# A change to a kernel

A Trainium2 kernel in raw Bass. Each change is traced through the code before it is run; then its result is given, and at the end why.

## The inputs

From the reference program:

~~~python
D_MODEL = 1024
BATCH = 1
SEQ = 256
DEPTH = 2
HEAD_DIM = 64
A_HEADS = 8
B_HEADS = 4
C_HEADS = 4
A_WIDTH = A_HEADS * HEAD_DIM
B_WIDTH = B_HEADS * HEAD_DIM
C_WIDTH = C_HEADS * HEAD_DIM
MIX_WIDTH = A_WIDTH + B_WIDTH + C_WIDTH
MOBA_BLOCK = 256
MOBA_TOPK = 3
MOBA_QCHUNK = 128
RET_CHUNK = 256
MLSTM_CHUNK = 128
PAD_MULT = 256
CONV_K = 4
RMS_EPS = 1e-6
HEAD_NORM_EPS = 1e-5
ROPE_BASE = 10000.0
SPLIT_SIZES = [A_WIDTH] * 4 + [B_WIDTH] * 4 + [C_WIDTH] * 5 + [C_HEADS, C_HEADS]
N_IN = sum(SPLIT_SIZES)
DEPTH_2 = 1
GRID_W = 64
D_MIX = D_MODEL
N_Q_HEADS = 8
N_KV_HEADS = 2
GQA_GROUP = N_Q_HEADS // N_KV_HEADS
ATTN_W = N_Q_HEADS * HEAD_DIM
KV_W = N_KV_HEADS * HEAD_DIM
LRU_W = D_MIX - ATTN_W
LRU_BLOCKS = 8
LRU_BW = LRU_W // LRU_BLOCKS
LRU_C = 8.0
CONV_W = 4
CONV_PAD_L = 2
ROPE_THETA = 10000.0
ROPE_HALF = HEAD_DIM // 2
Q_BLOCK = 128
N_EXPERTS = 32
TOP_K = 4
D_FF = D_MODEL
SWIGLU_ALPHA = 1.702
SWIGLU_LIMIT = 7.0
MOE_BLOCK = 256
NORM_EPS = 1e-5
def setup_inputs(seed=0):
    out = dict(first_inputs(seed))
    for name, value in second_inputs(seed + 1).items():
        if name != "x":
            out[name + "_2"] = value
    return out
def setup_inputs(seed=0):
    import zlib
    import numpy as np
    out = dict(_drawn_inputs(seed))
    spreads = {}
    factors = {'b_gate_2': 8.0, 'b_up_2': 24.172, 'b_down_2': 8.0}
    for name, (base, spread) in spreads.items():
        noise = np.random.default_rng([zlib.crc32(name.encode()), seed]).standard_normal(out[name].shape)
        drawn = base * np.exp(spread * noise) if base else spread * noise
        out[name] = __import__('jax').numpy.asarray(drawn.astype(out[name].dtype))
    for name, factor in factors.items():
        out[name] = (out[name] * factor).astype(out[name].dtype)
    return out
~~~

## The kernel

This version passes the check below. Parts that the changes do not touch are left out, as marked.

~~~python
from contextlib import ExitStack
import numpy as np
import concourse.bass as bass
from concourse import mybir
F32 = mybir.dt.float32
I32 = mybir.dt.int32
U32 = mybir.dt.uint32
ALU = mybir.AluOpType
ACT = mybir.ActivationFunctionType
AX = mybir.AxisListType.X
P = 128
D = 1024
S = 256
TC = S // P
KC = D // P
HD = 64
DEPTH = 2
# ... lines 18 to 21 left out
E = 32
TOPK = 4
T = 32
# ... lines 25 to 36 left out
BLOCK2_TURNS = 6
GATE_UP_LOADS = [(w, h) for h in range(2) for w in ("w_gate_2", "w_up_2")]
DOWN_LOADS = [("w_down_2", h) for h in range(2)]
EXPERT_TURNS = len(GATE_UP_LOADS) + len(DOWN_LOADS)
TR_L, PJ_L, SC_L = 16, 18, 27
ARG_L, RES_L, POW_L = 8, 10, 4
# ... lines 43 to 48 stand in the diff
BIAS_ROUND = 4
MAX_BLOCKS = 64
PACK_DOWNS, PACK_COUNT = 64, 512
TABLE = MAX_BLOCKS + S // T
FIRST_EXPERTS = 2
N_ROWS1 = 28
# ... lines 55 to 71 left out
def shape_constants():
# ... lines 73 to 108 left out
    t["iota64"] = np.tile(np.arange(TABLE, dtype=f), (P, 1))
# ... lines 110 to 122 left out
def build(nc, ins, out):
    consts_at = ins["consts_at"]
    ctx = ExitStack()
    with ctx:
        def sb(name, shape, dt=F32):
            return ctx.enter_context(nc.sbuf_tensor(name, shape, dt))
        def sem(name):
            return ctx.enter_context(nc.semaphore(name))
        ring = sb("ring", [P, SLOTS + 2, SLOT])
# ... lines 132 to 136 left out
        const = sb("const", [P, ins["consts"].shape[1]])
        def K(name):
            a, n = consts_at[name]
            return const[:, a:a + n]
        ident, ones = K("ident"), K("ones")
        x_mem = sb("x_mem", [P, TC * D + 6 * CAUSAL + 8 * S + C_HEADS * CAUSAL])
        x_mem5, mem34 = x_mem[:, 0:TC * D + 6 * CAUSAL], x_mem[:, TC * D + 6 * CAUSAL:]
        x = x_mem5[:, 0:TC * D].rearrange("p (c d) -> p c d", c=TC)
        xn = sb("xn", [P, TC, D])
        hT = before(1, 0, (KC, S))
        yT = hT
        rows = sb("rows", [P, P])
        cols_all = sb("cols_all", [P, P])
        gb_all = sb("gb_all", [C_HEADS, DEPTH, 2])
        hw_all = before(1, 3072, (DEPTH, 2, 256))
        roww = sb("roww", [P, D])
        qkw = sb("qkw", [P, 2, HD])
        brout = sb("brout", [P, E])
        small = sb("small", [P, 256])
        wr = sb("wr", [P, KC, E])
        mem1 = sb("mem1", [P, 8 * S])
        mem2 = sb("mem2", [P, 4 * 260])
# ... lines 159 to 162 left out
        vC = sb("vC", [P, TC, C_HEADS, HD + 1])
        cg = sb("cg", [P, TC, 264])
# ... lines 165 to 199 left out
        ao = four(xn_flat[:, 4 * S:8 * S])
        sqL, sqA = gate[1][1], sq2
        neg2, sum2, half_b = small[:, 80:88], small[:, 88:96], small[:, 192:208]
        def score_banks(pair):
            return PJ[0:2] if pair == 1 else SC
        SCORES_ARG, ONE_MINUS_ARG = (5, 6, 8, 9), (7, 10)
# ... lines 206 to 212 stand in the diff
        hid_at = sb("hid_at", [P, MAX_BLOCKS], I32)
        at = [0]
        def piece(*shape):
            n = int(np.prod(shape))
# ... lines 217 to 224 stand in the diff
        of_expert = piece(TABLE)[0:2 * E, :]
        blocks_of, block_0, block_1, slot_0, mine = (piece(1)[0:2 * E, :] for _ in range(5))
        n_total = sb("n_total", [P, 1], I32)
        in_use = vC[:, :, :, :].rearrange("p c h d -> p (c h d)")
        quarter = [slice(T * q, T * (q + 1)) for q in range(Q)]
# ... lines 230 to 236 stand in the diff
        gates_down = const[2 * E:3 * E, free_at + D:free_at + D + S]
        xs_sb, xT, hT_sb, y_sb = (mem1[:, QD * i:QD * (i + 1)] for i in range(4))
        h_sb, g_sb = (mem1[0:2 * T, 512 * i:512 * (i + 1)] for i in (2, 3))
        hT_all = x_mem[:, SLOT:SLOT + HIDDEN * QD]
        u_sb, tanh_g = (const[0:2 * T, free_at + D + 512 * i:free_at + D + 512 * (i + 1)] for i in range(2))
        flat = lambda a: a[:, :, :].rearrange("p c n -> p (c n)")
        selg = flat(cg)[:, 0:TC * P].rearrange("p (c n) -> p c n", c=TC)
        gT = flat(cg)[:, TC * P:TC * P + S]
        sel = in_use[:, 0:TC * T].rearrange("p (c n) -> p c n", c=TC)
        bsel = in_use[0:2 * E, TC * T:TC * T + T]
        lower, spot_terms, key_row = (in_use[0:2 * E, 128 + E * i:128 + E * (i + 1)] for i in range(3))
        spread, at_spot, earlier = (in_use[0:E, 128 + E * i:128 + E * (i + 1)] for i in range(3, 6))
        over_of = in_use[0:2 * E, 128 + 6 * E:128 + 6 * E + S // T]
        key_col, rank, spot = (in_use[0:2 * E, 128 + 6 * E + S // T + i:129 + 6 * E + S // T + i] for i in range(3))
        weight_slot = [ring[:, n, :] for n in range(8)] + [x_mem5[:, 0:SLOT]]
        assert len(weight_slot) == RING
        bank = [ctx.enter_context(nc.psum_tensor(f"bank{i}", [P, 512], F32)) for i in range(8)]
        PJ, TR, SC = bank[0:4], bank[4:6], bank[6:8]
# ... lines 255 to 259 left out
        x_in, consts_in = [sem(f"x_in{c}") for c in range(TC)], sem("consts_in")
        rows_in = sem("rows_in")
        ident_in = sem("ident_in")
        params_in, roww_in = sem("params_in"), sem("roww_in")
        w_in_slot = [sem(f"w_in_slot{i}") for i in range(SLOTS + 2)]
        expert_in = [sem(f"expert_in{i}") for i in range(RING)]
        half_used, down_used = sem("half_used"), sem("down_used")
        banks_clear = sem("banks_clear")
        load_begun = sem("load_begun")
        x_ready, xh_ready, sq_ready = sem("x_ready"), sem("xh_ready"), sem("sq_ready")
        xn_ready = sem("xn_ready")
        xw_ready = sem("xw_ready")
        tr_ready, tr_used = sem("tr_ready"), sem("tr_used")
        pj_ready, pj_used = sem("pj_ready"), sem("pj_used")
        sc_ready, sc_used = sem("sc_ready"), sem("sc_used")
        out_ready = sem("out_ready")
        act_arg, act_res = sem("act_arg"), sem("act_res")
        pow_arg, pow_res = sem("pow_arg"), sem("pow_res")
        probs_ready = sem("probs_ready")
        decay_ready, decay_squared = sem("decay_ready"), sem("decay_squared")
        qkC_ready, rotB_ready = sem("qkC_ready"), sem("rotB_ready")
        yC_ready, yB_ready = sem("yC_ready"), sem("yB_ready")
        fills = sem("fills")
        dve_step = sem("dve_step")
        xc_ready, lru_w_in, lru_w_zero = sem("xc_ready"), sem("lru_w_in"), sem("lru_w_zero")
        qk_ready, lru_ready, y2_ready = sem("qk_ready"), sem("lru_ready"), sem("y2_ready")
        bias_in, bdown_in, wr_in = sem("bias_in"), sem("bdown_in"), sem("wr_in")
        mask_ready, gates_ready, count_ready = sem("mask_ready"), sem("gates_ready"), sem("count_ready")
        tables_ready, first_ready = sem("tables_ready"), sem("first_ready")
        x_used, bias_added, counts_0 = sem("x_used"), sem("bias_added"), sem("counts_0")
        spread_ready, at_spot_ready, earlier_ready = sem("spread_ready"), sem("at_spot_ready"), sem("earlier_ready")
# ... lines 291 to 296 stand in the diff
        class Steps:
            def __init__(self, eng, s, base=0):
                self.eng, self.s, self.base, self.n = eng, s, base, 0
            def go(self, i):
                i.then_inc(self.s, 1)
                self.n += 1
            def wait(self):
                self.eng.wait_ge(self.s, self.base + self.n)
            def do(self, i):
                self.go(i)
                self.wait()
# ... lines 308 to 331 left out
        def _(sp):
# ... lines 333 to 339 left out
            def slot_free(turn, l):
# ... lines 341 to 346 left out
                sp.sem_inc(load_begun, 1)
# ... lines 348 to 391 left out
            for n in range(RING):
                free_before_experts(n)
                sp.sem_inc(load_begun, 1)
                e, at = load_of(n)
                load_turn(slice(e, e + 1), at, n)
            def reload(one, first_n, turns):
                through, expert = {}, {}
                for n in range(first_n, first_n + turns):
                    e, at = load_of(n)
                    if e not in through:
                        through[e] = sp.value_load(n_through[0:1, one(e)], min_val=1, max_val=MAX_BLOCKS - 1)
# ... lines 403 to 410 left out
                    sp.sem_inc(load_begun, 1)
# ... lines 412 to 432 left out
        def _(pool):
# ... lines 434 to 467 left out
            pool.memset(y_sb, 0.0).then_inc(zeroed, 1)
            pool.memset(gT, 0.0).then_inc(zeroed, 1)
            pool.memset(h_sb, 0.0).then_inc(zeroed, 1)
# ... lines 471 to 478 left out
            blocks = pool.value_load(n_total[0:1, 0:1], min_val=E, max_val=MAX_BLOCKS - 1)
# ... lines 480 to 483 left out
        def _(act):
# ... lines 485 to 494 left out
            for l in range(DEPTH):
# ... lines 496 to 556 left out
                for c in range(2):
                    b = unit(12 + c)[:, :].rearrange("p (c s) -> p c s", c=2)
                    A(agT[:, 2 * c:2 * c + 2, :], b, ACT.Copy)
                    used(A(eg[:, 2 * c:2 * c + 2, :], b, ACT.Tanh, scale=0.5))
                softmax_exp(2)
                for c in range(2):
                    b = unit(14 + c)
                    used(A(rawB[:, 2 * c:2 * c + 2, :], b[:, :].rearrange("p (c s) -> p c s", c=2), ACT.Copy))
                softmax_exp(3)
                for c in range(TC):
                    b = unit(16 + c)
                    A(vgB[:, c, :], b[:, :], ACT.Copy)
# ... lines 569 to 598 left out
            for c in range(TC):
                b = unit2(c)
                A(qk[:, c, 8:10, :], b[:, 0:P].rearrange("p (g d) -> p g d", d=HD), ACT.Copy)
                used2(A(v2[:, c, :], b[:, P:2 * P], ACT.Copy))
            for c in range(2):
                b = unit2(2 + c)
                used2(A(lraw[:, 2 * c:2 * c + 2, 2:2 + S], b[:, :].rearrange("p (c s) -> p c s", c=2), ACT.Copy))
            for c in range(TC):
                b = unit2(4 + c)
                used2(A(qk[:, c, 0:8, :].rearrange("p (j g) d -> p g j d", g=2),
                        b[:, :].rearrange("p (g j d) -> p g j d", g=2, d=HD), ACT.Copy))
            for d in range(2):
                for g in range(2):
                    for h in range(2):
                        b = unit2(6 + 4 * d + 2 * g + h)
                        for j in range(2):
                            c = 2 * h + j
                            i = A(gate[d][g][:, c, :], b[:, S * j:S * (j + 1)], ACT.Tanh, scale=0.5,
                                  bias=half_b[:, 8 * g + 4 * d + c:8 * g + 4 * d + c + 1])
# ... lines 618 to 623 left out
            def exponentials(pair):
                act.wait_ge(act_arg, DEPTH * ARG_L + SCORES_ARG[pair])
                for j in range(2):
                    for c in range(TC):
                        n = 2 * j + c
                        i = A(p2[:, 2 * (pair % 2) + j, S * c:S * (c + 1)], score_banks(pair)[j][:, S * c:S * (c + 1)], ACT.Exp,
                              scale=SCALE, bias=neg2[:, 4 * (pair % 2) + n:4 * (pair % 2) + n + 1],
# ... lines 631 to 654 left out
            for q in range(Q):
                w2 = roww[quarter[q], :].rearrange("k (h p b c) -> k h b p c", h=2, b=2, c=2)[:, q // 2, q % 2, :, :]
                A(w2q[quarter[q], :].rearrange("k (p c) -> k p c", c=2), w2, ACT.Copy).then_inc(w2q_ready, 1)
            for c in range(TC):
# ... lines 659 to 661 left out
                if c == 0:
                    act.wait_ge(rows0_turned, 1)
                    A(hT[:, 0:4, 0:P], PJ[0][:, :].rearrange("p (k s) -> p k s", k=4), ACT.Copy).then_inc(hT0_ready, 1)
            A(expL[:, 0, 0:1], ones[:, 0:1], ACT.Exp).then_inc(exp_ready, 1)
            act.wait_ge(pow_res, DEPTH * POW_L + 5)
            for c in range(TC):
                i = A(xn[:, c, :], x[:, c, :], ACT.Copy, scale=small[:, 32 + c:33 + c])
            i.then_inc(xn_ready, 1)
            act.wait_ge(exp_ready, 1)
            arg2()
            for c in range(TC):
# ... lines 673 to 680 stand in the diff
                act.wait_ge(ex["ht"], j + 1)
                A(hT_all[:, bass.ds(at, QD)], src, ACT.Copy).then_inc(ex["ht_out"], 1)
            def gate_up(j):
                act.wait_ge(ex["g"], j + 1)
                act.wait_ge(ex["h"], j + 1)
                A(u_sb, UB[2 * T:4 * T, :], ACT.Copy).then_inc(ex["uc"], 1)
                act.wait_ge(ex["ht"], j + 1)
                A(xT, XTB, ACT.Copy).then_inc(ex["xt_out"], 1)
# ... lines 689 to 691 left out
            blocks = act.value_load(n_total[0:1, 0:1], min_val=E, max_val=MAX_BLOCKS - 1)
            with act.Fori(0, blocks) as j:
                gate_up(j)
            turned_hidden(blocks, LAST_HTB)
# ... lines 696 to 704 left out
            for h in range(2):
                part = slice(512 * h, 512 * (h + 1))
                i = A(xn[:, 0, part], xn[:, 0, part], ACT.Copy, scale=small[:, 32:33])
# ... lines 708 to 711 left out
        def _(pe):
# ... lines 713 to 732 left out
            pe.sem_inc(pj_ready, PJ_0)
            pe.sem_inc(out_ready, OUT_0)
# ... lines 735 to 737 left out
            tp(TR[1][:, 0:n], rows[0:n, :], ident[0:n, 0:n]).then_inc(tr_ready, 1)
            def turn_chunk(banks, c):
                for n in range(2):
# ... lines 741 to 743 left out
                    i.then_inc(tr_ready, 1)
            for l in range(DEPTH):
# ... lines 746 to 749 left out
                def tr(u):
                    pe.wait_ge(tr_used, l * TR_L + max(u, 1))
                    return TR[u % 2]
# ... lines 753 to 774 left out
                def a_turn(pair):
                    pe.wait_ge(probs_ready, l * 4 + (pair + 1))
                    for h in (2 * pair, 2 * pair + 1):
# ... lines 778 to 780 left out
                        i.then_inc(tr_ready, 1)
                def a_out(pair):
                    b = sc([14, 17, 24, 25][pair])
                    pe.wait_ge(tr_used, l * TR_L + [9, 11, 13, 16][pair])
# ... lines 785 to 793 left out
                pe.wait_ge(tr_used, l * TR_L + 3)
# ... lines 795 to 801 left out
                pe.wait_ge(tr_used, l * TR_L + 5)
# ... lines 803 to 810 left out
                i.then_inc(tr_ready, 1)
# ... lines 812 to 827 left out
                i.then_inc(tr_ready, 1)
# ... lines 829 to 888 left out
                i.then_inc(tr_ready, 1)
# ... lines 890 to 899 left out
                pe.wait_ge(tr_used, l * TR_L + 14)
# ... lines 901 to 921 left out
                i.then_inc(tr_ready, 1)
                if l == DEPTH - 1:
                    pe.wait_ge(params_in, 16 * N_PARAM_LOADS)
                    pe.wait_ge(tr_used, DEPTH * TR_L)
                    tp(TR[0][:, 0:N_ROWS], rows[0:N_ROWS, :], ident[0:N_ROWS, 0:N_ROWS]).then_inc(tr_ready, 1)
                out_rows(3, agT[:, 3, :])
                pe.wait_ge(tr_used, l * TR_L + 17)
# ... lines 929 to 935 left out
            def tr2(u=0):
                pe.wait_ge(tr_used, tr_n[0] - 1)
                tr_n[0] += 1
                return TR[tr_n[0] % 2]
# ... lines 940 to 953 left out
            pe.wait_ge(tr_used, tr_n[0])
# ... lines 955 to 961 left out
            pe.wait_ge(tr_used, tr_n[0])
# ... lines 963 to 987 left out
            for chunks in ((4,), (0, 1), (2, 3)):
# ... lines 989 to 992 left out
                i.then_inc(tr_ready, 1)
            pe.wait_ge(tr_used, tr_n[0])
# ... lines 995 to 997 left out
            def turn2(pair):
                pe.wait_ge(probs_ready, DEPTH * 4 + pair + 1)
                for j in range(2):
# ... lines 1001 to 1005 left out
                    i.then_inc(tr_ready, 1)
            def out2(pair):
                pe.wait_ge(tr_used, tr_n[0])
# ... lines 1009 to 1014 left out
                i.then_inc(tr_ready, 1)
            w = [slot_cols(4, 512), slot_cols(5, 512)]
            def attn_rows(ks, first, chunks=range(TC)):
                pe.wait_ge(y2_ready, 1 if first else 2)
# ... lines 1019 to 1057 left out
            square_sums(1, sqL).then_inc(tr_ready, 1)
            lru_rows(1)
            lru_rows(2)
            pe.wait_ge(tr_used, tr_n[0])
# ... lines 1062 to 1095 left out
            def biases():
                for q in range(Q):
                    of = slice(E * (q // 2), E * (q // 2 + 1))
                    i = mm(gate_up_bank(q), bsel[of, :], bias[of, 512 * (q % 2):512 * (q % 2 + 1)], start=True, stop=False,
                           skip_group_check=True)
                i.then_inc(ex["bias"], 1)
            def add_up(turn):
                for q in range(Q):
                    c = (q + turn) % 2
                    half = slice(QD * (q % 2), QD * (q % 2 + 1))
# ... lines 1106 to 1108 left out
            def turn_rows(c):
                pe.wait_ge(x_ready, 2 * DEPTH + 5 + c)
                for n in range(2):
                    if c:
                        b = tr2()
# ... lines 1114 to 1118 left out
                    i.then_inc(tr_ready if (c, n) != (0, 0) else rows0_turned, 1)
# ... lines 1120 to 1137 left out
            pe.wait_ge(tr_used, first_turned)
            route(0)
            pe.wait_ge(tr_used, tr_n[0])
# ... lines 1141 to 1148 left out
            pe.wait_ge(mask_ready, 1)
            before = K("tri")
            counts, totals = PJ[0], PJ[1]
            mm(counts[:, 0:E], before, mask[:, 0, :], start=True, stop=True)
            mm(counts[:, E:2 * E], ones, mask[:, 0, :], start=True, stop=False, skip_group_check=True)
            mm(counts[:, E:2 * E], before, mask[:, 1, :], start=False, stop=True, skip_group_check=True).then_inc(out_ready, 1)
            mm(totals[:, 0:E], ones, mask[:, 0, :], start=True, stop=False, skip_group_check=True)
            mm(totals[:, 0:E], ones, mask[:, 1, :], start=False, stop=True, skip_group_check=True)
            for m in range(2):
                for c in range(TC):
                    i = mm(totals[E * m:E * (m + 1), E:E + 1], mask[:, c, :], ones[:, 0:1], start=(c == 0),
# ... lines 1160 to 1165 left out
            b = tr2()
            for c in range(TC):
                i = tp(b[0:E, P * c:P * (c + 1)], gates[:, c, :], ident)
            i.then_inc(tr_ready, 1)
            pe.wait_ge(spread_ready, 1)
            b = tr2()
            mm(b[0:2 * E, 0:E], ones[0:E, 0:2 * E], spread, start=True, stop=True).then_inc(tr_ready, 1)
            pe.wait_ge(ex["xs_out"], 1)
            turn_tokens2(UB, xs_sb).then_inc(ex["xt"], 1)
            pe.wait_ge(first_ready, 1)
            pe.wait_ge(earlier_ready, 1)
            b = tr2()
            for m in range(2):
                i = mm(b[E * m:E * (m + 1), 0:1], earlier, blocks_of[0:E, :], start=True, stop=True, skip_group_check=True)
            i.then_inc(tr_ready, 1)
            b = tr2()
            for c in range(TC):
                tp(b[0:E, P * c:P * (c + 1)], place[:, c, :], ident)
            pe.wait_ge(at_spot_ready, 1)
            mm(b[0:1, S:S + E], blocks_of[0:E, :], at_spot, start=True, stop=True, skip_group_check=True)
            mm(b[0:1, S + E:S + 2 * E], K("expert_no")[0:E, :], at_spot, start=True, stop=True,
               skip_group_check=True).then_inc(tr_ready, 1)
            pe.wait_ge(bias_in, 32)
# ... lines 1189 to 1195 stand in the diff
                    o = TABLE * (2 * n + c)
                    i = mm(b[:, o:o + TABLE], src[:, P * c:P * (c + 1)], of_expert[0:E, :], start=True, stop=True,
# ... lines 1198 to 1206 stand in the diff
                return i
            def gate_up(downs, j, weights):
                pe.wait_ge(ex["xt_out"], j + 1)
                gate_up_product(weights(0), weights(1), 0, range(4)).then_inc(half_used, 1)
                pe.wait_ge(ex["sel"], j + 2)
                pe.wait_ge(ex["gt_out"], downs + 1)
# ... lines 1213 to 1223 left out
                pe.sem_inc(banks_clear, 1)
                biases()
            def down(last, j, weights):
# ... lines 1227 to 1233 left out
                pe.sem_inc(banks_clear, 1)
# ... lines 1235 to 1242 left out
            def table(t, one, low, high):
                return pe.value_load(t[0:1, one], min_val=low, max_val=high)
# ... lines 1245 to 1247 left out
            def gate_up_then_down(e, one, at, rounds):
# ... lines 1249 to 1251 left out
                count = (of_e >> 9) + 1
                weights = lambda t: arrived_load(4 + EXPERT_TURNS * at + t, rounds)
                first = before_e + downs
                with pe.Fori(0, count) as b:
                    gate_up(before_e, first + b, weights)
                with pe.Fori(0, downs) as b:
                    down(first + count, before_e + b, weights)
                return first, count
            static = lambda e: slice(e, e + 1)
            with pe.Fori(0, expert_0) as b:
# ... lines 1262 to 1270 left out
            pe.sem_inc(banks_clear, 1)
# ... lines 1272 to 1280 left out
            for at in range(rest):
                last, count = gate_up_then_down(rounds * RING_EXPERTS + at + 1, static, at, rounds)
            blocks = last + count
            pe.wait_ge(ex["bias"], blocks + 1)
            pe.wait_ge(ex["xt_out"], blocks + 1)
            pe.wait_ge(ex["ht_out"], blocks + 1)
            pe.wait_ge(ex["h"], blocks + 1)
            pe.sem_inc(banks_clear, 1)
            turn_hidden(LAST_HTB).then_inc(ex["ht"], 1)
            with pe.Fori(0, count) as b:
                down(blocks, last + b, lambda t: arrived_load(E * EXPERT_TURNS - EXPERT_TURNS + t))
            pe.wait_ge(ex["y_out"], blocks + 1)
            pe.wait_ge(ex["gt_out"], blocks + 1)
            add_up(0).then_inc(ex["sum"], 1)
            pe.wait_ge(ex["sum"], blocks + 1)
            add_up(1).then_inc(ex["out"], 1)
        @block.vector
        def _(v):
            tt, ts, stt = v.tensor_tensor, v.tensor_scalar, v.scalar_tensor_tensor
            def bc(a, n):
                return a.unsqueeze(2).to_broadcast([a.shape[0], a.shape[1], n])
            for c in range(TC):
                v.wait_ge(x_in[c], 16)
                v.sem_inc(x_ready, 1)
            st = Steps(v, dve_step)
            n_sq, n_pow, n_tr = [0], [0], [1]
# ... lines 1307 to 1310 left out
            def tr2():
                n_tr[0] += 1
                v.wait_ge(tr_ready, n_tr[0])
                return TR[n_tr[0] % 2]
            def tr2_done(i):
                i.then_inc(tr_used, 1)
            def mean_square(c):
                n_sq[0] += 1
                v.wait_ge(sq_ready, n_sq[0])
                stt(out=small[:, c:c + 1], in0=small[:, 64 + 2 * c:65 + 2 * c], scalar=RMS_EPS,
# ... lines 1321 to 1332 left out
            v.wait_ge(tr_ready, 1)
            v.tensor_copy(cols_all[:, 0:DEPTH * N_ROWS1], TR[1][:, 0:DEPTH * N_ROWS1]).then_inc(tr_used, 1)
# ... lines 1335 to 1337 left out
            v.wait_ge(tr_used, 1)
# ... lines 1339 to 1341 left out
            for l in range(DEPTH):
# ... lines 1343 to 1346 left out
                def tr(u):
                    v.wait_ge(tr_ready, l * TR_L + (u + 2))
                    return TR[u % 2]
                def tr_done(i):
                    i.then_inc(tr_used, 1)
# ... lines 1352 to 1379 left out
                v.wait_ge(tr_used, l * TR_L + 6)
# ... lines 1381 to 1387 left out
                for j in range(4):
# ... lines 1389 to 1399 left out
                    if j < 3:
                        st.wait()
# ... lines 1402 to 1420 left out
                v.wait_ge(tr_used, l * TR_L + 7)
# ... lines 1422 to 1433 left out
                blocks = wC.rearrange("p h (j n) -> p h j n", j=3)[:, :, 0:3:2, :]
# ... lines 1435 to 1443 left out
                def a_softmax(pair):
# ... lines 1445 to 1453 left out
                    st.wait()
# ... lines 1455 to 1481 left out
                st.wait()
# ... lines 1483 to 1563 left out
            def mean_squares(c):
# ... lines 1565 to 1570 left out
                stt(out=argw, in0=arg, scalar=NORM_EPS, in1=argw, op0=ALU.mult, op1=ALU.add).then_inc(pow_arg, 1)
# ... lines 1572 to 1583 left out
            v.wait_ge(tr_used, 2 + DEPTH * TR_L)
# ... lines 1585 to 1593 left out
            def result2():
                res.n += 1
                res.wait()
# ... lines 1597 to 1620 left out
            for j in range(4):
# ... lines 1622 to 1628 left out
                if j < 3:
                    st.wait()
            v.wait_ge(xc_ready, 1)
            for c in range(TC):
# ... lines 1633 to 1642 left out
                st.wait()
# ... lines 1644 to 1651 left out
                st.wait()
# ... lines 1653 to 1687 left out
            def weighted(src, key, chunks, first, ready):
                for n, c in enumerate(chunks):
                    i = ts(yT[:, first + c, :], src[:, c, :], col(key, c), None, ALU.mult)
                    i.then_inc(ready, 1) if n == len(chunks) - 1 else st.go(i)
            def maxima2(pair):
                neg = neg2[:, 4 * (pair % 2):4 * (pair % 2) + 4]
                v.wait_ge(sc_ready, DEPTH * SC_L + 2 * pair + 2)
                for j in range(2):
                    scores = score_banks(pair)[j][:, :].rearrange("p (c k) -> p c k", c=2)
                    st.go(v.tensor_reduce(neg[:, 2 * j:2 * j + 2], scores, AX, ALU.max))
                st.wait()
# ... lines 1699 to 1707 left out
            def turned2(pair):
                for j in range(2):
                    b = tr2()
                    tr2_done(v.tensor_copy(pT2[:, j, :], b[:, :]))
            def out2(pair):
                b = tr2()
                r, c = HD * (pair % 2), pair // 2
                tr2_done(v.tensor_copy(ao[r:r + HD, c:c + 3:2, :], b[r:r + HD, :].rearrange("p (j s) -> p j s", j=2)))
# ... lines 1716 to 1729 left out
            v.wait_ge(tr_used, n_tr[0])
# ... lines 1731 to 1742 left out
            b = tr2()
# ... lines 1744 to 1746 left out
            v.sem_inc(tr_used, 1)
# ... lines 1748 to 1752 left out
            st.wait()
# ... lines 1754 to 1757 left out
            b = tr2()
            powered(ts(small[:, 0:4], b[:, 0:4], 1.0 / LRU, NORM_EPS, ALU.mult, ALU.add))
            v.sem_inc(tr_used, 1)
            def add_rows(bank, n, at, last=False):
                c, part = n // 2, slice(512 * (n % 2), 512 * (n % 2 + 1))
                i = stt(out=x[:, c, part], in0=bank[:, :], scalar=small[:, at + c:at + c + 1], in1=x[:, c, part], op0=ALU.mult,
                        op1=ALU.add)
                i.then_inc(x_ready, 1) if last else st.go(i)
            for c in range(TC):
# ... lines 1767 to 1769 left out
                st.wait()
# ... lines 1771 to 1774 left out
            iota = K("slot_iota")
            by_chunk = lambda a: a.rearrange("q (p c) -> q c p", c=2)
            as_chunks = lambda a: a.rearrange("q (c p) -> q c p", c=2)
            def select(at0, at1, ready, of=K("slot_iota")[:, 0:T]):
                st2.go(ts(sel[:, 0, :], of, at0, None, ALU.is_equal))
                ts(sel[:, 1, :], of, at1, None, ALU.is_equal).then_inc(ready, 1)
            def turned_rows(c, n):
                b = tr2()
                if c == 0:
                    b = PJ[n]
                tr2_done(v.tensor_copy(hT[:, 4 * n:4 * n + 4, P * c:P * (c + 1)], b[:, :].rearrange("p (k s) -> p k s", k=4)))
# ... lines 1786 to 1790 left out
            v.tensor_reduce(stacked, ident.rearrange("p (q e) -> p e q", q=Q), AX, ALU.add).then_inc(stacked_ready, 1)
            tt(bsel[:, :], ident[0:2 * E, 0:1].to_broadcast([2 * E, T]), ident[0:2 * E, E:E + 1].to_broadcast([2 * E, T]),
               ALU.add).then_inc(ex["bsel"], 1)
            v.wait_ge(logitsT_ready, 1)
            v.tensor_copy(logitsT[:, 0:P], PJ[0][:, 0:P]).then_inc(logitsT_out, 1)
            st.go(tt(K("tri"), K("tri"), ident, ALU.subtract))
# ... lines 1797 to 1802 stand in the diff
            for c in range(TC):
                st.go(stt(out=logits[:, c, :], in0=PJ[0][:, 2 * P + E * c:2 * P + E * (c + 1)], scalar=small[:, 32 + c:33 + c],
                          in1=brout[:, :], op0=ALU.mult, op1=ALU.add))
            st.wait()
# ... lines 1807 to 1820 stand in the diff
            st.go(v.tensor_reduce(rsum, gates, AX, ALU.add))
            v.wait_ge(out_ready, OUT_0 + OUT_L * DEPTH + 8)
            st.do(stt(out=place, in0=PJ[0][:, 0:2 * E].rearrange("p (c e) -> p c e", c=2), scalar=1.0, in1=mask,
                      op0=ALU.add, op1=ALU.mult))
            st2 = st
            select(place[:, 0, 0:1], place[:, 1, 0:1], ex["sel"], of=K("iota64")[:, 1:T + 1])
            st.do(v.reciprocal(rsum, rsum))
            tt(gates, gates, bc(rsum, E), ALU.mult).then_inc(gates_ready, 1)
            v.wait_ge(out_ready, OUT_0 + OUT_L * DEPTH + 9)
            st.go(tt(key_row, PJ[1][0:2 * E, 0:E], K("key_row")[0:2 * E, :], ALU.add))
            st.go(tt(key_col, PJ[1][0:2 * E, E:E + 1], K("key_col")[0:2 * E, :], ALU.add))
            st.do(v.tensor_copy(mine, PJ[1][0:2 * E, E:E + 1]))
            st.go(ts(lower, key_row, key_col, None, ALU.is_lt))
            st.do(ts(over_of, K("filled")[0:2 * E, :], mine, None, ALU.is_lt))
# ... lines 1835 to 1840 stand in the diff
            st.do(v.tensor_reduce(spot, spot_terms, AX, ALU.add))
            ts(spread, ident[0:E, 0:E], spot[0:E, :], None, ALU.mult).then_inc(spread_ready, 1)
            ts(at_spot, blocks[0:E, 0:E], spot[0:E, :], None, ALU.is_equal).then_inc(at_spot_ready, 1)
# ... lines 1844 to 1851 stand in the diff
            v.sem_inc(tr_used, 1)
# ... lines 1853 to 1873 stand in the diff
            tables = b[:, 0:4 * TABLE].rearrange("p (n c j) -> p n c j", n=2, c=TC)
            st.do(stt(out=slot_at, in0=blocks.unsqueeze(1).to_broadcast([P, TC, TABLE]), scalar=-float(T),
                      in1=tables[:, 0, :, :], op0=ALU.mult, op1=ALU.add))
            tr2_done(ts(slot_gate, tables[:, 1, :, :], 0.5, None, ALU.mult))
            v.wait_ge(tr_used, n_tr[0])
            v.sem_inc(ex["gt_out"], 1)
            v.sem_inc(ex["y_out"], 1)
            v.sem_inc(ex["h"], 1)
# ... lines 1882 to 1885 left out
            st.go(ts(packed_high[:, 1:E], nblk[:, 1:E], float(PACK_COUNT), -float(PACK_COUNT + PACK_DOWNS), ALU.mult, ALU.add))
            st.do(stt(out=packed_low[:, 1:E], in0=nblk[:, 0:E - 1], scalar=float(PACK_DOWNS - 1), in1=ncum[:, 0:E - 1],
                      op0=ALU.mult, op1=ALU.add))
            tt(packed[:, 1:E], packed_high[:, 1:E], packed_low[:, 1:E], ALU.add).then_inc(count_ready, 1)
            st.go(v.tensor_copy(gates_down, gatesT))
            st.wait()
            v.wait_ge(count_ready, 5)
            for c in range(TC):
                ts(selg[:, c, :], iota, slot_at[:, c, 0:1], slot_gate[:, c, 0:1], ALU.is_equal, ALU.mult).then_inc(ex["selg"], 1)
# ... lines 1895 to 1897 left out
            def gate_up(j, step):
                st2 = Steps(v, dve_step, step)
                v.wait_ge(ex["xs"], j + 2)
                v.wait_ge(ex["bias"], j + 1)
                tt(as_chunks(xs_sb), by_chunk(XGB[:, 0:QD]), by_chunk(w2q), ALU.mult).then_inc(ex["xs_out"], 1)
                for c in range(TC):
                    i = ts(sel[:, c, :], iota[:, 0:T], slot_at[:, c, bass.ds(j + 2, 1)], None, ALU.is_equal)
                    i.then_inc(ex["sel"], 1) if c else st2.go(i)
                v.wait_ge(half_used, j + 1)
                of = of_expert[0:2 * E, bass.ds(j + 1, 1)].to_broadcast([2 * E, T])
# ... lines 1908 to 1913 left out
                st2.do(stt(out=u_sb, in0=u_sb, scalar=1.0, in1=g_sb, op0=ALU.add, op1=ALU.mult))
                v.wait_ge(ex["eg"], j + 1)
                v.wait_ge(ex["ht"], j + 1)
                stt(out=chunked(h_sb), in0=natural(tanh_g), scalar=1.0, in1=natural(u_sb), op0=ALU.add,
                    op1=ALU.mult).then_inc(ex["h"], 1)
                assert st2.n == A_STEPS, f"A_STEPS = {st2.n}"
            def down(j):
# ... lines 1921 to 1923 left out
                for c in range(TC):
                    i = ts(selg[:, c, :], iota, slot_at[:, c, bass.ds(j + 1, 1)], slot_gate[:, c, bass.ds(j + 1, 1)], ALU.is_equal,
                           ALU.mult)
                    i.then_inc(ex["selg"], 1)
                v.wait_ge(ex["y"], j + 2)
                v.tensor_copy(y_sb, YB[:, 0:QD]).then_inc(ex["y_out"], 1)
# ... lines 1930 to 1936 stand in the diff
                before_e = number(n_first, bass.ds(e - 1, 1), 0, MAX_BLOCKS - 2)
                downs = number(n_blocks, bass.ds(e - 1, 1), 1, S // T)
                first = number(n_first, bass.ds(e, 1), 0, MAX_BLOCKS - 2)
                count = number(n_blocks, bass.ds(e, 1), 1, S // T)
                with v.Fori(0, count) as b:
                    gate_up(first + b, first * A_STEPS + b * A_STEPS + st_main)
                with v.Fori(0, downs) as b:
                    down(before_e + b)
            first = number(n_first, slice(E - 1, E), 0, MAX_BLOCKS - 2)
            count = number(n_blocks, slice(E - 1, E), 1, S // T)
            with v.Fori(0, count) as b:
                down(first + b)
            v.wait_ge(roww_in, 48)
            v.wait_ge(ex["out"], 1)
            for n in (2, 3, 0, 1):
                if n == 0:
                    act_done(17)
                c, part = n // 2, slice(512 * (n % 2), 512 * (n % 2 + 1))
                tt(xn[:, c, part], OUT[n][:, :], roww[:, part], ALU.mult).then_inc(ex["weighted"], 1)
            act_done(19)
            powered(stt(out=small[:, 0:2], in0=small[:, 64:68:2], scalar=NORM_EPS, in1=small[:, 65:69:2], op0=ALU.add,
                        op1=ALU.add))
            v.wait_ge(ex["weighted"], 4)
            for h in range(2):
                part = slice(512 * h, 512 * (h + 1))
# ... lines 1962 to 1981 left out
~~~

## The check

Each version is built for the chip and then run in the instruction-level simulator with its race detector on. The run must end, and the outputs must be finite and agree with the reference within bounds. A version can fail by a data race, a semaphore race, a deadlock, NaN or inf, wrong values, a read of memory that it has not written, or a refusal by the build. The simulator fills memory that was never written with NaN and refuses most reads of bytes that still belong to an earlier tile.

## Change 1, to the kernel above

~~~diff
--- before.py
+++ after.py
@@ -43,6 +43,7 @@
 OUT_L = 4
 PJ_0, OUT_0 = 5, 2
 A_STEPS = 3
+UNUSED = -3.0e38
 HIDDEN = 2 * (S // T) - 1
 RING = 9
 RING_EXPERTS = 3
@@ -206,7 +207,7 @@
         EXP_RES, ROOT_RES, SQUARE_RES = (5, 6, 7, 8), (9, 10), (11, 12)
         def lam(i):
             return small[:, 136 + 8 * i:144 + 8 * i]
-        top_at = sb("top_at", [P, TC, 8], U32)
+        n_block0 = sb("n_block0", [1, 1], I32)
         n_blocks, n_first = sb("n_blocks", [P, E], I32), sb("n_first", [P, E], I32)
         n_through, packed = sb("n_through", [P, E], I32), sb("packed", [P, E], I32)
         expert_at = sb("expert_at", [P, E], I32)
@@ -217,8 +218,10 @@
             a = mem2[:, at[0]:at[0] + n]
             at[0] += n
             return a if len(shape) == 1 else a.rearrange("p (c n) -> p c n", c=shape[0])
-        logits, mask, expL, gates = (piece(TC, E) for _ in range(4))
-        top, top_atf, place = piece(TC, 8), piece(TC, 8), piece(TC, E)
+        logits_kept, logits_left = piece(TC, E + TOPK), piece(TC, E + TOPK)
+        logits = logits_kept[:, :, 0:E]
+        mask, expL, gates = (piece(TC, E) for _ in range(3))
+        top, place = piece(TC, 8), piece(TC, E)
         negL, rsum = piece(TC), piece(TC)
         nblk, ncum, packed_high, packed_low = (piece(E) for _ in range(4))
         slot_at, slot_gate = piece(TC, TABLE), piece(TC, TABLE)
@@ -230,7 +233,6 @@
         stacked = piece(E)
         w2q = const[:, free_at + 2 * D + S:free_at + 2 * D + 2 * S]
         logitsT = mem1[:, 6 * QD:7 * QD]
-        same = in_use[:, 128:128 + TC * TOPK * E].rearrange("p (c k e) -> p c k e", c=TC, k=TOPK)
         gatesT = mem4[0:E, D:D + S]
         placeT = mem4[0:E, D + S:D + 2 * S]
         bias, bdown = const[0:2 * E, free_at:free_at + D], const[2 * E:3 * E, free_at:free_at + D]
@@ -291,6 +293,7 @@
         rows0_turned, hT0_ready, w2q_ready, stacked_ready = (sem(n) for n in ("rows0_turned", "hT0_ready", "w2q_ready", "stacked_ready"))
         logitsT_ready, logitsT_out, exp_ready, zeroed = (sem(n) for n in ("logitsT_ready", "logitsT_out", "exp_ready", "zeroed"))
         out_done = sem("out_done")
+        gatesT_ready, slot0_ready, placeT_ready = sem("gatesT_ready"), sem("slot0_ready"), sem("placeT_ready")
         ex = {n: sem("ex_" + n) for n in
               ("sel", "xs", "xs_out", "xt", "xt_out", "g", "uc", "gc", "eg", "h", "ht", "ht_out", "hs", "y", "y_out", "sum", "added",
                "selg", "gt", "gt_out", "bsel", "bias", "out", "weighted")}
@@ -673,8 +676,14 @@
                 i = A(expL[:, c, :], logits[:, c, :], ACT.Exp, bias=negL[:, c:c + 1])
             i.then_inc(act_res, 1)
             act.sem_inc(ex["ht_out"], 1)
+            turns = DEPTH * TR_L + 26
+            act.wait_ge(tr_ready, turns)
+            A(gatesT, TR[turns % 2][0:E, 0:S], ACT.Copy).then_inc(gatesT_ready, 1)
             act.wait_ge(ex["xt"], 1)
             A(xT, UB[:, 0:QD], ACT.Copy).then_inc(ex["xt_out"], 1)
+            act.wait_ge(slot0_ready, 1)
+            act.wait_ge(tr_ready, turns + 3)
+            A(placeT, TR[(turns + 3) % 2][0:E, 0:S], ACT.Identity, bias=slot_0[0:E, :]).then_inc(placeT_ready, 1)
             act.wait_ge(count_ready, 5)
             def turned_hidden(j, src=HTB):
                 at = act.value_load(hid_at[0:1, bass.ds(j, 1)], min_val=0, max_val=(HIDDEN - 1) * QD)
@@ -1189,7 +1198,11 @@
             pe.wait_ge(ex["xt_out"], 1)
             pe.wait_ge(ex["bsel"], 1)
             biases()
+            pe.wait_ge(counts_0, 1)
+            expert_0 = pe.value_load(n_block0[0:1, 0:1], min_val=1, max_val=S // T)
+            pe.wait_ge(zeroed, 3)
             pe.wait_ge(tables_ready, 1)
+            pe.wait_ge(placeT_ready, 1)
             b = tr2()
             for n, src in enumerate((placeT, gatesT)):
                 for c in range(TC):
@@ -1198,9 +1211,6 @@
                            skip_group_check=True)
             i.then_inc(tr_ready, 1)
             pe.sem_inc(ex["y"], 1)
-            pe.wait_ge(counts_0, 1)
-            expert_0 = pe.value_load(n_blocks[0:1, 0:1], min_val=1, max_val=S // T)
-            pe.wait_ge(zeroed, 3)
             def turn_hidden(dst=HTB):
                 for c in range(4):
                     i = tp(dst[:, 2 * T * c:2 * T * (c + 1)], h_sb[:, P * c:P * (c + 1)], ident[0:2 * T, 0:2 * T])
@@ -1797,6 +1807,7 @@
             v.wait_ge(logitsT_ready, 2)
             v.tensor_copy(logitsT[:, P:2 * P], PJ[1][:, 0:P]).then_inc(logitsT_out, 1)
             v.tensor_copy(hid_at[:, :], K("hid_at")).then_inc(count_ready, 1)
+            st.go(v.memset(logits_kept[:, :, E:E + TOPK], UNUSED))
             n_pow[0] += 1
             v.wait_ge(pow_res, n_pow[0])
             v.wait_ge(out_ready, OUT_0 + OUT_L * DEPTH + 7)
@@ -1807,14 +1818,13 @@
             for c in range(TC):
                 st.go(v.max(out=top[:, c, :], in_=logits[:, c, :]))
             st.wait()
+            st.go(v.memset(top[:, :, TOPK:8], UNUSED))
             arg2(ts(negL.unsqueeze(2), top[:, :, 0:1], -1.0, None, ALU.mult))
-            for c in range(TC):
-                st.go(v.max_index(top_at[:, c, :], top[:, c, :], logits[:, c, :]))
             st.wait()
-            st.do(v.tensor_copy(top_atf, top_at[:, :, :]))
-            st.do(tt(same, K("iota64")[:, 0:E].unsqueeze(1).unsqueeze(1).to_broadcast([P, TC, TOPK, E]),
-                     top_atf[:, :, 0:TOPK].unsqueeze(3).to_broadcast([P, TC, TOPK, E]), ALU.is_equal))
-            v.tensor_reduce(mask, same.rearrange("p c k e -> p c e k"), AX, ALU.add).then_inc(mask_ready, 1)
+            for c in range(TC):
+                st.go(v.match_replace(logits_left[:, c, :], top[:, c, :], logits_kept[:, c, :], UNUSED))
+            st.wait()
+            tt(mask, logits, logits_left[:, :, 0:E], ALU.not_equal).then_inc(mask_ready, 1)
             act_done(15)
             v.wait_ge(mask_ready, 1)
             st.do(tt(gates, expL, mask, ALU.mult))
@@ -1835,6 +1845,7 @@
             st.go(v.tensor_reduce(rank, lower, AX, ALU.add))
             v.tensor_reduce(blocks_of, over_of, AX, ALU.add).then_inc(first_ready, 1)
             st.wait()
+            v.tensor_copy(n_block0[0:1, :], blocks_of[0:1, :]).then_inc(counts_0, 1)
             blocks = K("iota64")
             st.do(stt(out=spot_terms, in0=blocks[0:2 * E, 0:E], scalar=rank, in1=K("spot_of_rank")[0:2 * E, :], op0=ALU.is_equal,
                       op1=ALU.mult))
@@ -1844,8 +1855,9 @@
             v.wait_ge(w2q_ready, 4)
             v.wait_ge(ex["xs"], 1)
             tt(as_chunks(xs_sb), by_chunk(GB[:, 0:QD]), by_chunk(w2q), ALU.mult).then_inc(ex["xs_out"], 1)
-            b = tr2()
-            tr2_done(v.tensor_copy(gatesT, b[0:E, 0:S]))
+            n_tr[0] += 1
+            v.wait_ge(gatesT_ready, 1)
+            v.sem_inc(tr_used, 1)
             b = tr2()
             ts(earlier, b[0:E, 0:E], spot[0:E, :], None, ALU.is_gt).then_inc(earlier_ready, 1)
             v.wait_ge(earlier_ready, 1)
@@ -1853,21 +1865,22 @@
             v.wait_ge(first_ready, 1)
             b = tr2()
             first = b[0:2 * E, 0:1]
+            ts(slot_0, first, float(T), -1.0, ALU.mult, ALU.add).then_inc(slot0_ready, 1)
             st.go(v.tensor_copy(block_0, first))
             st.go(tt(block_1, blocks_of, first, ALU.add))
-            tr2_done(ts(slot_0, first, float(T), -1.0, ALU.mult, ALU.add))
             st.wait()
-            v.wait_ge(tr_used, n_tr[0])
-            st.go(ts(of_expert, blocks[0:2 * E, :], block_0, None, ALU.is_ge))
+            v.wait_ge(slot0_ready, 1)
+            v.sem_inc(tr_used, 1)
+            st.do(ts(of_expert, blocks[0:2 * E, :], block_0, None, ALU.is_ge))
+            stt(out=of_expert, in0=blocks[0:2 * E, :], scalar=block_1, in1=of_expert, op0=ALU.is_lt, op1=ALU.mult).then_inc(tables_ready, 1)
             b = tr2()
-            st.do(ts(placeT, b[0:E, 0:S], slot_0[0:E, :], None, ALU.add))
-            stt(out=of_expert, in0=blocks[0:2 * E, :], scalar=block_1, in1=of_expert, op0=ALU.is_lt, op1=ALU.mult).then_inc(tables_ready, 1)
+            v.wait_ge(placeT_ready, 1)
             v.tensor_copy(n_blocks[0:1, :], b[0:1, S:S + E]).then_inc(counts_0, 1)
             v.tensor_copy(expert_at[0:1, :], b[0:1, S + E:S + 2 * E]).then_inc(count_ready, 1)
             st.go(v.tensor_copy(nblk[0:1, :], b[0:1, S:S + E]))
             st.wait()
             v.wait_ge(count_ready, 2)
-            v.wait_ge(counts_0, 1)
+            v.wait_ge(counts_0, 2)
             v.sem_inc(tr_used, 1)
             st.go(v.tensor_tensor_scan(ncum[0:1, :], ones[0:1, 0:E], nblk[0:1, :], 0.0, ALU.mult, ALU.add))
             b = tr2()
@@ -1930,7 +1943,7 @@
             def number(t, one, low, high):
                 return v.value_load(t[0:1, one], min_val=low, max_val=high)
             v.wait_ge(counts_0, 1)
-            count = number(n_blocks, slice(0, 1), 1, S // T)
+            count = number(n_block0, slice(0, 1), 1, S // T)
             with v.Fori(0, count) as b:
                 gate_up(b, b * A_STEPS + st_main)
             with v.Fori(1, E) as e:
~~~

### Trace

1. The diff, in order:
 - `UNUSED = -3.0e38`, a constant.
 - `top_at` is dropped; `n_block0` [1, 1] int32 is added.
 - Pieces of `mem2`: `logits_kept` and `logits_left` (2 x 36 each), with `logits` a view. `top_atf` and `same` are dropped.
 - Semaphores `gatesT_ready`, `slot0_ready`, `placeT_ready`.
 - ScalarE now writes `gatesT` from TR at `turns` and `placeT` from TR at `turns + 3`.
 - TensorE: `expert_0` comes from `n_block0` and loads earlier; there is a new wait on `placeT_ready`.
 - VectorE: two memsets to UNUSED, `match_replace`, and a mask by `not_equal`.
 - VectorE: `n_block0` copy with `counts_0`, TR hand-offs, `slot_0` and `of_expert` order, `counts_0` wait raised to 2.
 - The first loop count comes from `n_block0`.

2. Space. The printed pieces of `mem2` come to 144 + 192 + 16 + 64 + 4 + 128 + 288 + 72 + 5 + 32 = 945 columns, and `mem2` has 4 * 260 = 1040. The growth there is 64 columns. It fits, as far as the printed pieces show.

3. Does the new mask choose exactly four experts? `v.max` gives eight values; the memset then overwrites columns 4 to 7 of `top` with UNUSED. `st.wait()` before it completes the max. `negL` reads column 0 only, disjoint from the memset. The second `st.wait()` covers the memset. `match_replace` therefore has four real values and four UNUSED, and the last four columns of `logits_kept` hold UNUSED, so those match there and replace like with like. Only the four largest logits differ in `logits_left`, and `st.wait()` precedes the `not_equal`. The padding memset is `st.go` and is covered by the later `st.wait()` after the logits. This closes.

4. `n_block0`. The lines are:
`st.go(v.tensor_reduce(rank, lower, AX, ALU.add))`
`v.tensor_reduce(blocks_of, over_of, AX, ALU.add).then_inc(first_ready, 1)`
`st.wait()`
`v.tensor_copy(n_block0[0:1, :], blocks_of[0:1, :]).then_inc(counts_0, 1)`
Does anything order the copy's read of `blocks_of` behind the reduce that writes it? `st.wait()` waits on `dve_step` for the value `base + n`, and `n` rises only in `Steps.go`. The second reduce increments `first_ready`, not `dve_step`. So the wait covers `rank` and says nothing about `blocks_of`.
The producer is the instruction immediately in front, with only a sequencer wait between. That wait can be met as soon as the `rank` reduce completes.

5. Is program order on VectorE enough here? The Trainium skill's VectorE page says the drain does not make a same-engine read-after-write safe, and that a [P, 1] reduce result used by the next operation was read stale with no semaphore between them. `blocks_of` is exactly such a [P, 1] result. The existing VectorE code places `v.wait_ge(first_ready, 1)` further down, before `block_1` reads `blocks_of`; TensorE waits on `first_ready` too. The new copy is above that wait. The read of `blocks_of` at row 0 is therefore unordered with its write, on every run. This is a data race.

6. ScalarE's turn number. `turns = 2 * 16 + 26 = 58`, bank TR[0]. Which turn is the gates transpose? Turns through the layers: 1 + 32 + 1 (parameter rows) = 34, as `v.wait_ge(tr_used, 2 + DEPTH * TR_L)` agrees. Then come q and k (3, from the `chunks` loop), four pairs at two turns plus one output (12), one `b = tr2()` for the square sums, and three row turns, since only `(0, 0)` goes to `rows0_turned`. That gives 53 plus the transposes of `xn`, whose calls are left out. If they take two chunks of two, the gates transpose would be turn 58 in TR[0], as `turns` has it; with one turn more it would be turn 59 in TR[1], not 58. In that case ScalarE would read TR[0] with nothing holding back TensorE's turn 60. The deciding calls are left out, so this stays a suspicion. It too would be an unordered access.

7. If `turns` is the right number, do the hand-offs hold? Gates: ScalarE copies, then VectorE waits `gatesT_ready` and increments `tr_used`, so TensorE's reuse of that bank two turns later is held. Place: the `placeT` read waits `slot0_ready` and the turn; VectorE reads `b[0:1, S:S + E]` of that bank only after `placeT_ready`, so the two engines do not meet in the bank. ScalarE's Identity with a [E, 1] SBUF bias and a PSUM input is a legal form. TensorE waits `placeT_ready`, and `tables_ready` for `of_expert`. `gatesT` reaches TensorE because ScalarE writes it ahead of `placeT`; `placeT_ready` comes from the later instruction of ScalarE's strict FIFO, and VectorE's `gatesT_ready` wait precedes `tables_ready`. This closes.

8. Does ScalarE's new wait make a cycle? The gates wait needs TensorE's transpose after `gates_ready`, which needs `act_done(15)`, already signalled by the exponentials before it. `ex["xt"]` needs `ex["xs_out"]`, which VectorE issues before its `gatesT_ready` wait. `slot0_ready` follows TensorE's `earlier` product, which needs VectorE's `tr_used` after `gatesT_ready`. No cycle appears in the printed lines.

9. `counts_0` now rises twice, both from VectorE in order: 1 after `n_block0`, 2 after `n_blocks`. TensorE waits 1 and reads only `n_block0`. VectorE waits 2 before `nblk` follows on, and its loop count reads `n_block0`. Readers of `n_blocks` in left-out lines cannot be checked.

10. `of_expert`: `st.do` completes the `is_ge` before the in-place multiply; `block_1` is covered by `st.wait()` before that. `slot_0` completes by `slot0_ready` before the bank is released. These close.

11. Weighing. The unordered read of `blocks_of` is certain from the printed lines on every schedule, and it is met at the instruction that fills `n_block0`, before TensorE or VectorE uses the count. The turn number is a second, uncertain fault of the same kind. The forecast is that the race detector reports a data race on `blocks_of` between the reduce and the copy.

Verdict before the run: it fails with a data race (chance of passing: 6 in 100).

### Result

The version failed with a data race.

~~~text
RaceCondition: Single-core race (core 0)
READ(mem2) without proper synchronization with prior op WRITE(mem2) which is DVE instruction #512, but this READ is only synchronized with DVE instructions through #511.
Prior Instruction I-5094 : DVE TensorReduce out=[dt.float32@mem2_set+908:[[1040, 64], [1, 1]]] in=[dt.float32@vC_set+320:[[520, 64], [1, 8]]] op=AluOpType.add axis=AxisListType.X  update:S[first_ready]++1
Current Instruction I-5096 : DVE TensorCopy wait:S[dve_step]>=304 out=[dt.int32@n_block0_set:[[1, 1], [1, 1]]] in=[dt.float32@mem2_set+908:[[1040, 1], [1, 1]]]  update:S[counts_0]++1
~~~

## Trying a fix

Steps 4 and 5 found it: I-5094, DVE #512, is the `blocks_of` reduce that raises only `first_ready`; I-5096 is the `n_block0` copy, whose `dve_step` >= 304 reaches #511, the `rank` reduce. The copy needs a wait on `first_ready`.

~~~diff
--- before.py
+++ after.py
@@ -1846,4 +1846,5 @@
             v.tensor_reduce(blocks_of, over_of, AX, ALU.add).then_inc(first_ready, 1)
             st.wait()
+            v.wait_ge(first_ready, 1)
             v.tensor_copy(n_block0[0:1, :], blocks_of[0:1, :]).then_inc(counts_0, 1)
             blocks = K("iota64")
~~~

The reduce itself raises `first_ready`, so the copy now starts after `blocks_of` is written. The wait needs nothing from another engine, so it cannot close a cycle, and it leaves the counts of `dve_step` and `counts_0` unchanged. The remaining risk is `turns`: the calls that fix its value are left out, and if 58 is one too low, a race on TR or wrong gates will show next. Chance of passing: 77 in 100.

The patched version passed the check.

The run confirms the cure: the copy into `n_block0` now starts only after `blocks_of` is written, and no second fault shows in the simulator; the version was not run on a chip. The forecast's doubt about `turns` was a guess at left-out lines, and no such fault appeared with 58 kept. The patch gives up VectorE's issue of the copy while that reduce may still run. The later `v.wait_ge(first_ready, 1)` is redundant now.

## Why change 1 failed

The rule that decides the case is on the Trainium skill's VectorE page: the drain does not make a same-engine read-after-write safe, and a semaphore between the two is one of the things that removes the stale read. Before the change, VectorE read `blocks_of` only after the `v.wait_ge(first_ready, 1)` further down. A chip would be exposed too: the page measured stale reads of this kind, though not with this exact copy.

The trace in hindsight. Step 4 decided it, and steps 4 and 5 hold: the wait covers `rank` "and says nothing about `blocks_of`".



Step 6 rested on left-out calls and a guess, "If they take two chunks of two". The patched version keeps `turns = DEPTH * TR_L + 26`, 58, so the simulator's pass speaks against that doubt. Step 9's doubt about readers of `n_blocks` in left-out lines found no support in that pass either.

Step 1 lists `same` among the pieces of `mem2`, but it was a view of `in_use`, which lies in `vC`; the sums of step 2 do not count it, so nothing rests on the slip. Step 9's "before `nblk` follows on" is loose: the copy into `nblk` stands before the wait for 2, and that wait holds back the release of the bank and the scan.

To carry over. When a change adds a VectorE read of what VectorE itself wrote, check which semaphore that producer increments: `st.wait()` counts only instructions passed to `go`, so it does not cover a later one that increments another semaphore.
